# Ordering of the ScalarE squared-row statistics that feed the RMS norms

A Trainium2 kernel in raw Bass, reviewed for correctness before it was run.

## The reference

~~~python
import math
import jax, jax.numpy as jnp
from jax import lax
import numpy as np
D_MODEL = 2048
BATCH = 1
SEQ = 256
DEPTH = 2
N_MIXERS = 2
RMS_EPS = 1e-6
LN_EPS = 1e-5
CONV_WIDTH = 31
DA_HEADS = 8
DA_HEAD_DIM = D_MODEL // (2 * DA_HEADS)
DA_V_DIM = 2 * DA_HEAD_DIM
ROPE_THETA = 500000.0
ROT_DIM = DA_HEAD_DIM // 4
Q_BLOCK = 128
D_FF = 5504
FFN_CONV_WIDTH = 3
N_CONF = (DEPTH + 1) // 2
N_ATTN = DEPTH // 2
kernel_name = "hybrid_conformer_diffattn_convffn"
def rms_norm(x, g):
    xf = x.astype(jnp.float32)
    y = xf * lax.rsqrt(jnp.mean(xf * xf, axis=-1, keepdims=True) + RMS_EPS)
    return y.astype(x.dtype) * g
def layer_norm(x, g, b):
    xf = x.astype(jnp.float32)
    mu = jnp.mean(xf, axis=-1, keepdims=True)
    var = jnp.mean(jnp.square(xf - mu), axis=-1, keepdims=True)
    y = (xf - mu) * lax.rsqrt(var + LN_EPS)
    return y.astype(x.dtype) * g + b
def causal_dwconv(x, w, b):
    k = w.shape[0]
    c = x.shape[-1]
    y = lax.conv_general_dilated(
        x, w[:, None, :].astype(x.dtype), window_strides=(1,),
        padding=[(k - 1, 0)], dimension_numbers=("NWC", "WIO", "NWC"),
        feature_group_count=c)
    return y + b
def partial_rope(x, positions):
    half = ROT_DIM // 2
    inv_freq = ROPE_THETA ** (-jnp.arange(half, dtype=jnp.float32) / half)
    ang = positions.astype(jnp.float32)[..., None] * inv_freq
    cos = jnp.cos(ang)[:, :, None, :]
    sin = jnp.sin(ang)[:, :, None, :]
    xr = x[..., :ROT_DIM].astype(jnp.float32)
    x1, x2 = xr[..., :half], xr[..., half:]
    rot = jnp.concatenate([x1 * cos - x2 * sin, x2 * cos + x1 * sin], axis=-1)
    return jnp.concatenate([rot.astype(x.dtype), x[..., ROT_DIM:]], axis=-1)
def conformer_conv(x, w_in, b_in, dw, dw_b, ln_g, ln_b, w_out, b_out):
    h = x @ w_in + b_in
    a, gate = jnp.split(h, 2, axis=-1)
    h = a * jax.nn.sigmoid(gate)
    h = causal_dwconv(h, dw, dw_b)
    h = jax.nn.silu(layer_norm(h, ln_g, ln_b))
    return h @ w_out + b_out
def diff_attention(x, positions, w_qkv, lq1, lk1, lq2, lk2, subln_g, w_o, layer_idx):
    b, s, _ = x.shape
    qkv = x @ w_qkv
    q, k, v = jnp.split(qkv, [2 * DA_HEADS * DA_HEAD_DIM, 4 * DA_HEADS * DA_HEAD_DIM], axis=-1)
    q = q.reshape(b, s, 2 * DA_HEADS, DA_HEAD_DIM)
    k = k.reshape(b, s, 2 * DA_HEADS, DA_HEAD_DIM)
    v = v.reshape(b, s, DA_HEADS, DA_V_DIM)
    q = partial_rope(q, positions) * (DA_HEAD_DIM ** -0.5)
    k = partial_rope(k, positions)
    lam_init = 0.8 - 0.6 * math.exp(-0.3 * layer_idx)
    lam = (jnp.exp(jnp.sum(lq1.astype(jnp.float32) * lk1.astype(jnp.float32)))
           - jnp.exp(jnp.sum(lq2.astype(jnp.float32) * lk2.astype(jnp.float32)))
           + lam_init)
    n_blk = s // Q_BLOCK
    q_blocks = q.reshape(b, n_blk, Q_BLOCK, 2 * DA_HEADS, DA_HEAD_DIM).transpose(1, 0, 2, 3, 4)
    key_idx = jnp.arange(s)
    neg = jnp.finfo(jnp.float32).min
    def one_block(args):
        qi, blk = args
        sc = jnp.einsum("bqhd,bkhd->bhqk", qi, k).astype(jnp.float32)
        q_idx = blk * Q_BLOCK + jnp.arange(Q_BLOCK)
        mask = key_idx[None, :] <= q_idx[:, None]
        sc = jnp.where(mask, sc, neg)
        p = jax.nn.softmax(sc, axis=-1).reshape(b, DA_HEADS, 2, Q_BLOCK, s)
        a = p[:, :, 0] - lam * p[:, :, 1]
        return jnp.einsum("bhqk,bkhe->bqhe", a.astype(v.dtype), v)
    o = lax.map(one_block, (q_blocks, jnp.arange(n_blk)))
    o = o.transpose(1, 0, 2, 3, 4).reshape(b, s, DA_HEADS, DA_V_DIM)
    o = rms_norm(o, subln_g) * (1.0 - lam_init)
    return o.reshape(b, s, DA_HEADS * DA_V_DIM) @ w_o
def conv_ffn(x, w_gate, w_up, dw, dw_b, w_down):
    g = causal_dwconv(x @ w_gate, dw, dw_b)
    return (jax.nn.silu(g) * (x @ w_up)) @ w_down
def setup_inputs(seed: int = 0) -> dict:
    key = jax.random.key(seed)
    ks = jax.random.split(key, 32)
    f32 = jnp.float32
    D, F = D_MODEL, D_FF
    def nrm(k, shape, scale):
        return jax.random.normal(k, shape, f32) * scale
    x = jax.random.normal(ks[0], (BATCH, SEQ, D), f32)
    positions = jnp.broadcast_to(jnp.arange(SEQ, dtype=jnp.int32)[None, :], (BATCH, SEQ))
    return {
        "x": x,
        "positions": positions,
        "norm_mix": 1.0 + nrm(ks[1], (DEPTH, D), 0.01),
        "norm_ffn": 1.0 + nrm(ks[2], (DEPTH, D), 0.01),
        "norm_final": 1.0 + nrm(ks[3], (D,), 0.01),
        "conv_w_in": nrm(ks[4], (N_CONF, D, 2 * D), D ** -0.5),
        "conv_b_in": nrm(ks[5], (N_CONF, 2 * D), 0.01),
        "conv_dw": nrm(ks[6], (N_CONF, CONV_WIDTH, D), CONV_WIDTH ** -0.5),
        "conv_dw_b": nrm(ks[7], (N_CONF, D), 0.01),
        "conv_ln_g": 1.0 + nrm(ks[8], (N_CONF, D), 0.01),
        "conv_ln_b": nrm(ks[9], (N_CONF, D), 0.01),
        "conv_w_out": nrm(ks[10], (N_CONF, D, D), D ** -0.5),
        "conv_b_out": nrm(ks[11], (N_CONF, D), 0.01),
        "attn_w_qkv": nrm(ks[12], (N_ATTN, D, 2 * DA_HEADS * DA_HEAD_DIM * 2 + DA_HEADS * DA_V_DIM), D ** -0.5),
        "attn_lq1": nrm(ks[13], (N_ATTN, DA_HEAD_DIM), 0.1),
        "attn_lk1": nrm(ks[14], (N_ATTN, DA_HEAD_DIM), 0.1),
        "attn_lq2": nrm(ks[15], (N_ATTN, DA_HEAD_DIM), 0.1),
        "attn_lk2": nrm(ks[16], (N_ATTN, DA_HEAD_DIM), 0.1),
        "attn_subln_g": 1.0 + nrm(ks[17], (N_ATTN, DA_V_DIM), 0.01),
        "attn_w_o": nrm(ks[18], (N_ATTN, DA_HEADS * DA_V_DIM, D), (DA_HEADS * DA_V_DIM) ** -0.5),
        "ffn_w_gate": nrm(ks[19], (DEPTH, D, F), D ** -0.5),
        "ffn_w_up": nrm(ks[20], (DEPTH, D, F), D ** -0.5),
        "ffn_dw": nrm(ks[21], (DEPTH, FFN_CONV_WIDTH, F), FFN_CONV_WIDTH ** -0.5),
        "ffn_dw_b": nrm(ks[22], (DEPTH, F), 0.01),
        "ffn_w_down": nrm(ks[23], (DEPTH, F, D), F ** -0.5),
    }
def reference(x, positions, norm_mix, norm_ffn, norm_final,
              conv_w_in, conv_b_in, conv_dw, conv_dw_b, conv_ln_g, conv_ln_b,
              conv_w_out, conv_b_out,
              attn_w_qkv, attn_lq1, attn_lk1, attn_lq2, attn_lk2, attn_subln_g, attn_w_o,
              ffn_w_gate, ffn_w_up, ffn_dw, ffn_dw_b, ffn_w_down):
    for i in range(DEPTH):
        h = rms_norm(x, norm_mix[i])
        j = i // N_MIXERS
        if i % N_MIXERS == 0:
            mix = conformer_conv(h, conv_w_in[j], conv_b_in[j], conv_dw[j], conv_dw_b[j],
                                 conv_ln_g[j], conv_ln_b[j], conv_w_out[j], conv_b_out[j])
        else:
            mix = diff_attention(h, positions, attn_w_qkv[j], attn_lq1[j], attn_lk1[j],
                                 attn_lq2[j], attn_lk2[j], attn_subln_g[j], attn_w_o[j], i)
        x = x + mix
        h = rms_norm(x, norm_ffn[i])
        x = x + conv_ffn(h, ffn_w_gate[i], ffn_w_up[i], ffn_dw[i], ffn_dw_b[i], ffn_w_down[i])
    return rms_norm(x, norm_final)
_drawn_inputs = setup_inputs
def setup_inputs(seed=0):
    import zlib
    import numpy as np
    out = dict(_drawn_inputs(seed))
    spreads = {}
    factors = {'norm_mix': 5.653,
     'norm_ffn': 6.009,
     'norm_final': 34.613,
     'conv_b_in': 5.719,
     'conv_ln_g': 5.95,
     'conv_ln_b': 5.543,
     'conv_b_out': 9.286,
     'attn_lq1': 64.0,
     'attn_lk1': 51.52,
     'attn_subln_g': 64.0,
     'ffn_dw_b': 8.0,
     'conv_dw_b': 6.0,
     'attn_lq2': 5.556,
     'attn_lk2': 6.058}
    for name, (base, spread) in spreads.items():
        noise = np.random.default_rng([zlib.crc32(name.encode()), seed]).standard_normal(out[name].shape)
        drawn = base * np.exp(spread * noise) if base else spread * noise
        out[name] = __import__('jax').numpy.asarray(drawn.astype(out[name].dtype))
    for name, factor in factors.items():
        out[name] = (out[name] * factor).astype(out[name].dtype)
    return out
~~~

## The kernel before

This version failed with a data race:

~~~text
RaceCondition: Single-core race (core 0)
WRITE(sb_square) without proper synchronization with prior op WRITE(sb_square) which is Activation instruction #15, but this WRITE is only synchronized with Activation instructions through #12.
Prior Instruction I-661 : ACT Activation wait:S[x_loaded0]>=16 out=[dt.float32@sb_square_set:[[512, 128], [1, 512]], dt.float32@sb_sq_parts_set:[[40, 128], [1, 1]]] in=[dt.float32@sb_resid_set:[[4096, 128], [1, 512]], 0, 1, 0] func=ActivationFunctionType.Square  update:S[squared]++1
Current Instruction I-662 : ACT Activation out=[dt.float32@sb_square_set:[[512, 128], [1, 512]], dt.float32@sb_sq_parts_set+4:[[40, 128], [1, 1]]] in=[dt.float32@sb_resid_set+2048:[[4096, 128], [1, 512]], 0, 1, 0] func=ActivationFunctionType.Square  update:S[squared]++1
~~~

Parts that the change does not touch are left out, as marked.

~~~python
from contextlib import ExitStack
import numpy as np
import concourse.bass as bass
from concourse import mybir
P = 128
F32 = mybir.dt.float32
F32R = mybir.dt.float32r
I32 = mybir.dt.int32
ALU = mybir.AluOpType
ACT = mybir.ActivationFunctionType
AX = mybir.AxisListType
HEADS = 8
ROPE_THETA = 500000.0
RMS_EPS = 1e-6
LN_EPS = 1e-5
LAMBDA_INIT = 0.8 - 0.6 * float(np.exp(-0.3))
X_PARTS = 4
STAGES = 4
PIECES = 4
BANKS = 4
BLOCK_TILES = 16
PI_INT = int("3243F6A8885A308D313198A2E03707344A4093822299F31D0082EFA98EC4E6C89", 16)
# ... lines 23 to 48 left out
def trunk(nc, x_in, positions, norm_mix, norm_ffn, norm_final, conv_w_in, conv_b_in, conv_dw, conv_dw_b,
          conv_ln_g, conv_ln_b, conv_w_out, conv_b_out, attn_w_qkv, attn_lq1, attn_lk1, attn_lq2, attn_lk2,
          attn_subln_g, attn_w_o, ffn_w_gate, ffn_w_up, ffn_dw, ffn_dw_b, ffn_w_down, rope_rows, out):
    _, T, D = x_in.shape
    F = ffn_w_gate.shape[2]
    TAPS = conv_dw.shape[1]
    FTAPS = ffn_dw.shape[1]
    KD, KF, TB = D // P, F // P, T // P
    PAD, FPAD = TAPS - 1, FTAPS - 1
    SCALE = float(P) ** -0.5
    ROT = 32
    assert T == 256 and TB == 2 and KD == 16 and D == HEADS * 2 * P and F % P == 0 and KF % 2 == 1
    WIDE = 4 * P
    KB = BLOCK_TILES // 4
    CH = D // WIDE
    ND = (KF + KB - 1) // KB
    NB = {"conv_out": KD // KB, "down0": ND, "v": KD // KB, "wo": KD // KB, "down1": ND}
    B, C = {}, {}
    blocks = units = 0
    for name, nb, ncks in [("conv_in", 2 * KD, 2 * KD), ("conv_out", CH * KD // KB, CH * TB), ("up0", 2 * KF, 2 * KF),
                           ("down0", CH * ND, CH * TB), ("qk", 2 * KD, 2 * KD), ("v", CH * KD // KB, CH * TB),
                           ("wo", CH * KD // KB, CH * TB), ("up1", 2 * KF, 2 * KF), ("down1", CH * ND, CH * TB)]:
        B[name], C[name] = blocks, units
        blocks, units = blocks + nb, units + ncks
    BLOCKS = blocks
    SHORT = {B[name] + ND * c + ND - 1 for name in ("down0", "down1") for c in range(CH)}
# ... lines 75 to 78 left out
    PE_TAPS = TAPS // 2
    AHEAD = TAPS - 4
    CONSTS = 6
# ... lines 82 to 85 left out
    GATE = {"up0": 0, "up1": KF}
    ACTED = {"up0": KD, "up1": KD + KF}
    BATCH = 4
# ... lines 89 to 93 left out
    STAT = {name: n for n, name in enumerate(["input", "conv_out", "down0", "wo", "down1"])}
    with ExitStack() as ctx:
        def sb(name, shape, dt=F32, stack=ctx):
            return stack.enter_context(nc.sbuf_tensor("sb_" + name, shape, dt))
        def sem(name):
            return ctx.enter_context(nc.semaphore(name))
# ... lines 100 to 121 left out
        square = sb("square", [P, WIDE])
        sq_parts = sb("sq_parts", [P, len(STAT), TB, CH])
        sq_sum = sb("sq_sum", [P, len(STAT), TB])
        row_scale = sb("row_scale", [P, len(STAT), TB])
# ... lines 126 to 165 left out
        probs = sb("probs", [P, 3 * P], stack=attn_mem)
        negl = sb("negl", [P, 3 * P], stack=attn_mem)
        maxes = sb("maxes", [P, 4], stack=attn_mem)
        biases = sb("biases", [P, 4], stack=attn_mem)
        sums = sb("sums", [P, 4], stack=attn_mem)
        recips = sb("recips", [P, 4], stack=attn_mem)
        lam_rec = sb("lam_rec", [P, 2], stack=attn_mem)
        table = sb("table", [P, T], stack=attn_mem)
        sin_r = sb("sin_r", [ROT, T], stack=attn_mem)
        v_tok = sb("v_tok", [P, 2, TB, 4 * P], stack=attn_mem)
        o_sq = sb("o_sq", [P, 2, 2 * T], stack=attn_mem)
        o_sum = sb("o_sum", [P, 2, T], stack=attn_mem)
        o_rms = sb("o_rms", [P, 2, T], stack=attn_mem)
        o_n = sb("o_n", [P, 2, 2 * T], stack=attn_mem)
        attn_mem.close()
        hidden = sb("hidden", [P, KF, 2 * T], F32R)
        acc = ctx.enter_context(nc.psum_tensor("acc", [P, BANKS, 2 * T], F32))
        aux = ctx.enter_context(nc.psum_tensor("aux", [P, 4, 2 * T], F32))
        landed = [sem(f"landed{s}") for s in range(STAGES)]
        x_loaded = [sem(f"x_loaded{h}") for h in range(X_PARTS)]
        par_d_loaded, par_c_loaded, par_f_loaded, rope_loaded, lam_loaded, stored = map(
            sem, ["par_d_loaded", "par_c_loaded", "par_f_loaded", "rope_loaded", "lam_loaded", "stored"])
        hi_ready, lo_ready, pieces_done = map(sem, ["hi_ready", "lo_ready", "pieces_done"])
        evacuated = sem("evacuated")
        corr_ready = sem("corr_ready")
        gate_ready, gate_acted = sem("gate_ready"), sem("gate_acted")
        value_ready, operand_hi, operand_ready = map(sem, ["value_ready", "operand_hi", "operand_ready"])
        squared, sq_ready, root_ready, diag_row_ready, stat_ready, rms_ready = map(
            sem, ["squared", "sq_ready", "root_ready", "diag_row_ready", "stat_ready", "rms_ready"])
        resid_turned = sem("resid_turned")
        bias_loaded, gain_loaded, gained, const_ready = map(sem, ["bias_loaded", "gain_loaded", "gained", "const_ready"])
        consts_ready = sem("consts_ready")
        par_turned, par_kept = sem("par_turned"), sem("par_kept")
        x_turned, x_acted, x_scaled = map(sem, ["x_turned", "x_acted", "x_scaled"])
        diag_ready, last_gated, last_taps, first_conv, shift_ready, deviated, dev_squared, dev_added, ln_ready, ln_root, ln_scaled, ln_silu = map(
            sem, ["diag_ready", "last_gated", "last_taps", "first_conv", "shift_ready", "deviated", "dev_squared", "dev_added", "ln_ready", "ln_root", "ln_scaled",
                  "ln_silu"])
        qk_ready, scored, biased, exped, prob_ready, prob_turned, prob_kept = map(
            sem, ["qk_ready", "scored", "biased", "exped", "prob_ready", "prob_turned", "prob_kept"])
        o_ready, o_squared, o_summed, o_stat, o_root, o_normed = map(
            sem, ["o_ready", "o_squared", "o_summed", "o_stat", "o_root", "o_normed"])
        angle_ready, angle_abs, angle_acted, lam_summed, lam_exped = map(
            sem, ["angle_ready", "angle_abs", "angle_acted", "lam_summed", "lam_exped"])
        row_scaled = [sem(f"row_scaled{b}") for b in range(TB)]
        dve_step, pool_step = sem("dve_step"), sem("pool_step")
        def tiled(w):
            return w.rearrange("(k p) (c n) -> p k c n", p=P, n=P)
        def rows_of(w):
            return w.rearrange("(k p) c -> p k c", p=P)
        w_in_v, w_qkv_v = map(tiled, (conv_w_in[0], attn_w_qkv[0]))
        gate_v, up_v = ([tiled(w[l]) for l in range(2)] for w in (ffn_w_gate, ffn_w_up))
        w_out_r, v_r, w_o_r = rows_of(conv_w_out[0]), rows_of(attn_w_qkv[0][:, 2 * D:3 * D]), rows_of(attn_w_o[0])
        down_r = [rows_of(ffn_w_down[l]) for l in range(2)]
        block = ctx.enter_context(nc.Block())
        @block.sync
        def _(sp):
            def load(i, n, view, k0, tiles, chunk, before="split"):
                per, first = n
                if before == "split":
                    sp.wait_ge(lo_ready, 2 * per * i + 2 * (first - STAGES) + 2 - SPLIT0)
                elif before == "used":
                    sp.wait_ge(pieces_done, 2 * per * i + 2 * (first - STAGES) + 2)
                slot = first % STAGES
                sp.dma_start(stage[:, slot, 0:tiles * P].rearrange("p (k n) -> p k n", n=P),
                             view[:, k0:k0 + tiles, chunk, :]).then_inc(landed[slot], 16)
            def conv_in_pair(i, e, before="used"):
                for g in range(2):
                    load(i, (4, 2 * e + g), w_in_v, 0, KD, 2 * i + e + (1 - g) * KD, before)
            def wide(name, view, used=0, between=None):
                for c in range(CH):
                    for j in range(NB[name]):
                        n = B[name] + NB[name] * c + j
                        if n - B[name] < used:
                            sp.wait_ge(pieces_done, 2 * (n - STAGES) + 2)
                        else:
                            sp.wait_ge(lo_ready, 2 * (n - STAGES) + 2 - SPLIT0)
                        sp.dma_start(stage[:, n % STAGES, 0:WIDE * depth(n)].rearrange("p (k n) -> p k n", n=WIDE),
                                     view[:, KB * j:KB * j + depth(n), WIDE * c:WIDE * (c + 1)]
                                     ).then_inc(landed[n % STAGES], 16)
                    if between and c == 0:
                        between()
            def up_turn(i, base, layer, pairs=2):
                for e in range(pairs):
                    load(i, (4, base + 2 * e), gate_v[layer], 0, KD, 2 * i + e)
                    load(i, (4, base + 2 * e + 1), up_v[layer], 0, KD, 2 * i + e)
            def up(base, layer):
                with sp.Fori(0, KF // 2) as i:
                    up_turn(i, base, layer)
                up_turn(KF // 2, base, layer, 1)
            width = D // X_PARTS
            for h in range(X_PARTS):
                sp.dma_start(resid[:, :, h * width:(h + 1) * width],
                             x_in[0].rearrange("(b p) d -> p b d", p=P)[:, :, h * width:(h + 1) * width]
                             ).then_inc(x_loaded[h], 16)
            conv_in_pair(0, 0, None)
            sp.dma_start(rows_t[:, :], conv_dw[0]).then_inc(par_c_loaded, 16)
            at = 0
            for v in (conv_dw_b, conv_ln_g, conv_ln_b, attn_subln_g):
                v = v[0].rearrange("(c p) -> c p", p=P)
                sp.dma_start(rows_c[at:at + v.shape[0], :], v).then_inc(par_c_loaded, 16)
                at += v.shape[0]
            for n, v in enumerate((attn_lq1, attn_lq2, attn_lk1, attn_lk2)):
                sp.dma_start(lam_rows[:, n, :], v[0:1, :].to_broadcast([P, P])).then_inc(lam_loaded, 16)
            conv_in_pair(0, 1, None)
            for layer in range(2):
                sp.dma_start(rows_f[layer * KF:(layer + 1) * KF, 0:FTAPS, :],
                             ffn_dw[layer].rearrange("k (c p) -> c k p", p=P)).then_inc(par_f_loaded, 16)
                sp.dma_start(rows_f[layer * KF:(layer + 1) * KF, FTAPS, :],
                             ffn_dw_b[layer].rearrange("(c p) -> c p", p=P)).then_inc(par_f_loaded, 16)
            sp.dma_start(bias_rows[:, :], conv_b_out[0:1, :].to_broadcast([P, D])).then_inc(bias_loaded, 16)
            with sp.Fori(1, KD // 2) as i:
                for e in range(2):
                    conv_in_pair(i, e)
            wide("conv_out", w_out_r, STAGES)
            up(B["up0"], 0)
            wide("down0", down_r[0])
            with sp.Fori(0, HEADS) as i:
                for j in range(4):
                    load(i, (4, B["qk"] + j), w_qkv_v, 0, KD, 2 * i + j % 2 + j // 2 * KD)
            wide("v", v_r)
            wide("wo", w_o_r)
            up(B["up1"], 1)
            def load_gain():
                sp.wait_ge(pieces_done, 2 * B["down1"])
                sp.dma_start(gain_rows[:, :], norm_final.rearrange("(b d) -> b d", b=1).to_broadcast([P, D])
                             ).then_inc(gain_loaded, 16)
            wide("down1", down_r[1], between=load_gain)
            out_v = out[0].rearrange("(b p) d -> b p d", p=P)
            for h, cols in enumerate((slice(D - WIDE, D), slice(0, D - WIDE))):
                for b in range(TB):
                    sp.wait_ge(row_scaled[b], h + 1)
                    sp.dma_start(out_v[b][:, cols], resid[:, b, cols]).then_inc(stored, 16)
            sp.wait_ge(stored, 16 * 2 * TB)
        @block.gpsimd
        def _(pool):
            nc.gpsimd.memset(ident[:, :], 0.0).then_inc(consts_ready, 1)
            nc.gpsimd.memset(mask[:, :, :], 0.0).then_inc(consts_ready, 1)
            nc.gpsimd.memset(ones[:, :], 1.0).then_inc(consts_ready, 1)
            pool.wait_ge(consts_ready, 3)
            nc.gpsimd.affine_select(out=ident[:, :], in_=ident[:, :], compare_op=ALU.not_equal, fill=1.0, base=0,
                                    pattern=[[-1, P]], channel_multiplier=1).then_inc(consts_ready, 1)
            for b in (0, 2):
                nc.gpsimd.affine_select(out=mask[:, b, :], in_=mask[:, b, :], compare_op=ALU.is_ge,
                                        fill=-3.0e38, base=0, pattern=[[-1, P]],
                                        channel_multiplier=1).then_inc(consts_ready, 1)
            own = Steps(pool, pool_step)
            ang, quot = sin_t, cos_t
            MAGIC = 1.5 * 2.0 ** 23
            PIECE_COUNT, SCALES = 5, (18, 9, 0)
            own.turn(0, 2 + len(SCALES) * (2 + 2 * PIECE_COUNT) + 1)
            pool.wait_ge(rope_loaded, 32)
            own.mark(nc.gpsimd.tensor_copy(quot[:, :], pos_i[:, :]))
            own.wait()
            own.mark(nc.gpsimd.tensor_scalar(ang[:, :], quot[:, :], rope_c[:, 0:1], None, ALU.mult))
            own.wait()
            for s in SCALES:
                own.mark(nc.gpsimd.tensor_scalar(quot[:, :], ang[:, :], float(2.0 ** -s / (2 * np.pi)), MAGIC,
                                                 ALU.mult, ALU.add))
                own.wait()
                own.mark(nc.gpsimd.tensor_scalar(quot[:, :], quot[:, :], MAGIC, None, ALU.subtract))
                own.wait()
                for c in two_pi_pieces(s, PIECE_COUNT):
                    own.mark(nc.gpsimd.tensor_scalar(turns_2pi[:, :], quot[:, :], -c, None, ALU.mult))
                    own.wait()
                    own.mark(nc.gpsimd.tensor_tensor(ang[:, :], ang[:, :], turns_2pi[:, :], ALU.add))
                    own.wait()
            own.mark(nc.gpsimd.tensor_scalar(ang[:, :], ang[:, :], float(np.float32(3.1415925)),
                                             float(np.float32(-3.1415925)), ALU.min, ALU.max))
            own.wait()
            nc.gpsimd.tensor_scalar(quot[:, :], ang[:, :], -1.0, None, ALU.mult).then_inc(angle_ready, 1)
            own.done()
        @block.scalar
        def _(act):
            at = 0
            for v in (norm_mix.rearrange("l (c p) -> (l c) p", p=P), norm_ffn.rearrange("l (c p) -> (l c) p", p=P),
                      conv_b_in[0].rearrange("(c p) -> c p", p=P)):
                act.dma_start(rows_d[at:at + v.shape[0], :], v).then_inc(par_d_loaded, 16)
                at += v.shape[0]
            act.dma_start(rope_c[:, :], rope_rows).then_inc(rope_loaded, 16)
            act.dma_start(pos_i[:, :], positions[0:1, :].to_broadcast([ROT, T])).then_inc(rope_loaded, 16)
            def warm_up(func):
                nc.scalar.activation(warm[:, :], const[:, 0:1], func)
            def hi(i, n, h, free=True):
                per, first = n
                size, off = columns(first)[h], h * columns(first)[0]
                if h == 0:
                    act.wait_ge(landed[first % STAGES], 16 * (per // STAGES * i + first // STAGES + 1))
                if free:
                    act.wait_ge(pieces_done, 2 * per * i + 2 * first + h + 1 - PIECES)
                nc.scalar.activation(w_hi[:, (2 * first + h) % PIECES, 0:size],
                                     stage[:, first % STAGES, off:off + size], ACT.Copy).then_inc(hi_ready, 1)
            def copy_corr(i, base_block, block_n, chunk_n, corr_n):
                act.wait_ge(pieces_done, 2 * 4 * i + 2 * (base_block + block_n) + 2)
                nc.scalar.activation(corr[:, chunk_n % BANKS, :], acc[:, chunk_n % BANKS, T:2 * T],
                                     ACT.Copy).then_inc(corr_ready, 1)
            def operand(i, dst, src, scale, oper):
                nc.scalar.activation(dst, src, ACT.Copy, scale=scale).then_inc(operand_hi, 1)
            def squares(n, c, unit0):
                for b in range(TB):
                    act.wait_ge(evacuated, BANKS + unit0 + TB * c + b + 1)
                    nc.scalar.activation(square[:, :], resid[:, b, WIDE * c:WIDE * (c + 1)], ACT.Square,
                                         accum_out=sq_parts[:, n, b, c:c + 1]).then_inc(squared, 1)
            def rms_root(n):
                act.wait_ge(sq_ready, n + 1)
                nc.scalar.activation(row_scale[:, n, :], sq_sum[:, n, :], ACT.Sqrt, bias=const[:, 0:1],
                                     scale=1.0 / D).then_inc(root_ready, 1)
            act.wait_ge(par_kept, 1)
            act.wait_ge(const_ready, 3)
            warm_up(ACT.Square)
            for c in range(0, KD, 2):
                act.wait_ge(x_turned, c + 1)
                nc.scalar.activation(x_op[:, c, :], aux[:, c % BANKS, 0:T], ACT.Copy,
                                     scale=par_d[:, c:c + 1]).then_inc(x_acted, 1)
            for c in range(CH):
                act.wait_ge(x_loaded[c], 16)
                for b in range(TB):
                    nc.scalar.activation(square[:, :], resid[:, b, WIDE * c:WIDE * (c + 1)], ACT.Square,
                                         accum_out=sq_parts[:, 0, b, c:c + 1]).then_inc(squared, 1)
            act.wait_ge(lam_summed, 1)
            nc.scalar.activation(lam_exp[:, :], lam_sum[:, :], ACT.Exp).then_inc(lam_exped, 1)
            def dev_square(c, j):
                act.wait_ge(deviated, c + 1)
                act.wait_ge(dev_added, c + 1)
                nc.scalar.activation(dev_sq[:, j, :], conv[:, c, :], ACT.Square).then_inc(dev_squared, 1)
            def conv_in_turn(i, first):
                for e in range(2):
                    if not first:
                        dev_square(2 * i + e - 2, e)
                    elif e == 0:
                        rms_root(STAT["input"])
                    act.wait_ge(evacuated, 4 * i + 2 * e + 1 + BANKS)
                    nc.scalar.activation(acted[:, e, :], scaled[:, 0, :], ACT.Sigmoid,
                                         bias=par_d[:, bass.ds(5 * KD + 2 * i + e, 1)]).then_inc(gate_acted, 1)
            conv_in_turn(0, True)
            with act.Fori(1, KD // 2 - 1) as i:
                conv_in_turn(i, False)
            for k in range(PE_TAPS):
                ins = nc.scalar.activation(diagonals[:, k * P:(k + 1) * P], ident[:, :], ACT.Copy,
                                           scale=taps[:, KD - 1, TAPS - PE_TAPS + k:TAPS - PE_TAPS + k + 1])
            ins.then_inc(diag_ready, 1)
            conv_in_turn(KD // 2 - 1, False)
            act.wait_ge(angle_abs, 1)
            nc.scalar.activation(cos_t[:, :], cos_t[:, :], ACT.Sin, bias=const[0:ROT, 2:3],
                                 scale=-1.0).then_inc(angle_acted, 1)
            nc.scalar.activation(sin_t[:, :], sin_t[:, :], ACT.Sin, scale=rope_c[:, 1:2]).then_inc(angle_acted, 1)
            for b in range(2):
                for h in range(2):
                    hi(0, (4, B["conv_out"] + b), h, free=False)
            for e in range(2):
                dev_square(KD - 2 + e, e)
            act.wait_ge(ln_ready, 1)
            nc.scalar.activation(ln_var[:, :], ln_var[:, :], ACT.Sqrt, bias=const[:, 1:2]).then_inc(ln_root, 1)
            for b in range(KD // BATCH):
                act.wait_ge(ln_scaled, b + 1)
                for c in range(BATCH * b, BATCH * (b + 1)):
                    nc.scalar.activation(conv[:, c, :], conv[:, c, :], ACT.Silu,
                                         bias=par_c[:, 2 * KD + c:2 * KD + c + 1],
                                         scale=par_c[:, KD + c:KD + c + 1]).then_inc(ln_silu, 1)
                act.wait_ge(ln_silu, BATCH * (b + 1))
                nc.scalar.activation(conv_op[:, BATCH * b:BATCH * (b + 1), 0:T], conv[:, BATCH * b:BATCH * (b + 1), :],
                                     ACT.Copy).then_inc(operand_hi, 1)
            def norm_hi(n, c, gain):
                for f in range(4):
                    k = 4 * c + f
                    act.wait_ge(resid_turned, 4 * CH * (n - 1) + k + 1)
                    operand(0, normed[:, k, 0:T], aux[:, f, 0:T], par_d[:, gain * KD + k:gain * KD + k + 1], 0)
            def project(name, gain):
                n = STAT[name]
                for c in range(CH):
                    for j in range(NB[name]):
                        m = B[name] + NB[name] * c + j
                        if j == 0 and c > 0:
                            squares(n, c - 1, C[name])
                        if m + 2 < BLOCKS:
                            hi(0, (0, m + 2), 0)
                        if j == 0 and c > 0 and gain is not None:
                            norm_hi(n, c - 1, gain)
                        if m + 2 < BLOCKS:
                            hi(0, (0, m + 2), 1)
                        if c == CH - 1 and j == 0:
                            warm_up(ACT.Sqrt)
                squares(n, CH - 1, C[name])
                if gain is not None:
                    norm_hi(n, CH - 1, gain)
                rms_root(n)
            def hidden_high(i, name, e):
                act.wait_ge(value_ready, GATE[name] + 2 * i + e + 1)
                operand(i, hidden[:, 2 * i + e, 0:T], acted[:, e, :], 1.0, 0)
            def up_turn(i, name, layer, first=None, pairs=2):
                for e in range(pairs):
                    n = B[name] + 2 * e
                    f = 2 * i + e
                    hi(i, (4, n + 2), 0)
                    copy_corr(i, B[name], 2 * e, C[name] + 2 * e, 0)
                    if e == 1:
                        hidden_high(i, name, 0)
                    elif first is None:
                        hidden_high(i - 1, name, 1)
                    hi(i, (4, n + 2), 1)
                    hi(i, (4, n + 3), 0)
                    act.wait_ge(gate_ready, GATE[name] + 2 * i + e + 1)
                    nc.scalar.activation(acted[:, e, :], scaled[:, e, :], ACT.Silu,
                                         bias=par_f[:, layer, bass.ds(FTAPS * KF + f, 1)]).then_inc(gate_acted, 1)
                    copy_corr(i, B[name], 2 * e + 1, C[name] + 2 * e + 1, 0)
                    hi(i, (4, n + 3), 1)
            def up(name, layer, before):
                up_turn(0, name, layer, before)
                warm_up(ACT.Silu)
                with act.Fori(1, KF // 2) as i:
                    up_turn(i, name, layer)
                up_turn(KF // 2, name, layer, pairs=1)
                hidden_high(KF // 2, name, 0)
            project("conv_out", 2)
            up("up0", 0, "conv_out")
            project("down0", 1)
            def exps(i):
                for e in range(2):
                    for b in range(TB):
                        if e == 0 and b == 0:
                            act.wait_ge(biased, i)
                        lo, up_ = (0, P) if b == 0 else (P, 3 * P)
                        nc.scalar.activation(expo[:, e, lo:up_], score[:, e, lo:up_], ACT.Exp,
                                             bias=biases[:, 2 * e + b:2 * e + b + 1], scale=SCALE,
                                             accum_out=sums[:, 2 * e + b:2 * e + b + 1]).then_inc(exped, 1)
            def keep_probs(i):
                act.wait_ge(prob_turned, i)
                nc.scalar.activation(probs_t[:, i - 1, :], aux[:, 2, 0:3 * P], ACT.Copy).then_inc(prob_kept, 1)
            def qk_turn(i, before):
                for j in range(4):
                    hi(i, (4, B["qk"] + j + 2), 0)
                    copy_corr(i, B["qk"], j, C["qk"] + j, 0)
                    hi(i, (4, B["qk"] + j + 2), 1)
                    if j == 1 and before:
                        exps(i)
                    if j == 3 and before:
                        keep_probs(i)
            qk_turn(0, False)
            warm_up(ACT.Exp)
            with act.Fori(1, HEADS) as i:
                qk_turn(i, True)
            def root_of(i, e):
                act.wait_ge(o_stat, 2 * i + e + 1)
                nc.scalar.activation(o_rms[:, e, :], aux[:, 3, e * T:(e + 1) * T], ACT.Sqrt, bias=const[:, 0:1],
                                     scale=1.0 / (2 * P)).then_inc(o_root, 1)
            def squares_of(i, e):
                act.wait_ge(o_ready, 2 * i + e + 1)
                nc.scalar.activation(o_sq[:, e, :], aux[:, 1 + e, :], ACT.Square).then_inc(o_squared, 1)
            def heads_hi(i, e):
                act.wait_ge(o_normed, 2 * i + e + 1)
                for v in range(2):
                    operand(i, heads_op[:, 4 * i + 2 * e + v, 0:T], o_n[:, e, v * T:(v + 1) * T],
                            subln[:, v:v + 1], 0)
            def v_turn(i, first):
                for j in range(4):
                    hi(0, (0, B["v"] + 4 * i + j + 2), 0)
                    hi(0, (0, B["v"] + 4 * i + j + 2), 1)
                    if first and j == 1:
                        exps(HEADS)
                    elif first and j == 3:
                        keep_probs(HEADS)
                    elif j == 0 and not first:
                        squares_of(i - 1, 0)
                    elif j == 1 and not first:
                        root_of(i - 1, 0)
                        squares_of(i - 1, 1)
                    elif j == 2 and not first:
                        root_of(i - 1, 1)
                        heads_hi(i - 1, 0)
                    elif j == 3 and not first:
                        heads_hi(i - 1, 1)
            v_turn(0, True)
            warm_up(ACT.Sqrt)
            for i in range(1, CH):
                v_turn(i, False)
            last = CH - 1
            squares_of(last, 0)
            root_of(last, 0)
            squares_of(last, 1)
            heads_hi(last, 0)
            root_of(last, 1)
            heads_hi(last, 1)
            project("wo", 3)
            up("up1", 1, "wo")
            project("down1", None)
            act.wait_ge(rms_ready, len(STAT))
            act.wait_ge(gained, TB * (CH - 1))
            rows = resid[:, 0, 0:D - WIDE]
            nc.scalar.activation(rows, rows, ACT.Copy, scale=row_scale[:, STAT["down1"], 0:1]).then_inc(row_scaled[0], 1)
        @block.vector
        def _(dve):
            own = Steps(dve, dve_step)
            def lo(i, n, h):
                per, first = n
                size, off = columns(first)[h], h * columns(first)[0]
                dve.wait_ge(hi_ready, 2 * per * i + 2 * first + h + 1 - SPLIT0)
                slot = (2 * first + h) % PIECES
                nc.vector.tensor_tensor(w_lo[:, slot, 0:size], stage[:, first % STAGES, off:off + size],
                                        w_hi[:, slot, 0:size].bitcast(F32), ALU.subtract).then_inc(lo_ready, 1)
            def chunk_sum(dst, i, chunk_n, corr_n):
                dve.wait_ge(corr_ready, 4 * i + corr_n + 1)
                nc.vector.tensor_tensor(dst, acc[:, chunk_n % BANKS, 0:T], corr[:, chunk_n % BANKS, :],
                                        ALU.add).then_inc(evacuated, 1)
                dve.wait_ge(evacuated, 4 * i + chunk_n + 1 + BANKS)
            def low_part(dst, src, scale, count):
                dve.wait_ge(operand_hi, count)
                nc.vector.scalar_tensor_tensor(out=dst[:, T:2 * T], in0=src, scalar=scale,
                                               in1=dst[:, 0:T].bitcast(F32), op0=ALU.mult,
                                               op1=ALU.subtract).then_inc(operand_ready, 1)
            def row_squares(n):
                dve.wait_ge(squared, TB * CH * (n + 1))
                nc.vector.tensor_reduce(sq_sum[:, n, :], sq_parts[:, n, :, :], AX.X, ALU.add).then_inc(sq_ready, 1)
            def row_scales(n, last=False):
                dve.wait_ge(root_ready, n + 1)
                nc.vector.reciprocal(row_scale[:, n, :], row_scale[:, n, :]).then_inc(rms_ready, 1)
                dve.wait_ge(rms_ready, n + 1)
                if not last:
                    for b in range(TB):
# ... lines 583 to 763 left out
            def regain(c):
                dve.wait_ge(gain_loaded, 16)
                dve.wait_ge(squared, TB * (CH * STAT["down1"] + c + 1))
                for b in range(TB):
                    cols = resid[:, b, WIDE * c:WIDE * (c + 1)]
                    nc.vector.tensor_tensor(cols, cols, gain_rows[:, WIDE * c:WIDE * (c + 1)],
                                            ALU.mult).then_inc(gained, 1)
            def project(name, gain, bias=False):
                if bias:
                    own.turn(0, TB * CH)
                for c in range(CH):
                    for j in range(NB[name]):
                        m = B[name] + NB[name] * c + j
# ... lines 777 to 788 left out
                    if c == 0 and bias:
                        own.wait()
                        own.done()
                evict(name, CH - 1)
                row_squares(STAT[name])
                if gain is not None:
                    norm_low(name, CH - 1, gain)
            def hidden_low(i, name, e):
                low_part(hidden[:, 2 * i + e, :], acted[:, e, :], 1.0, OPER[name] + 2 * i + e + 1)
# ... lines 798 to 917 left out
            MAXIMA, COMBINE = 2 + 4, 2 + 2
# ... lines 919 to 988 left out
            for b in range(TB):
                cols = resid[:, b, D - WIDE:D]
                nc.vector.scalar_tensor_tensor(out=cols, in0=cols, scalar=row_scale[:, STAT["down1"], b:b + 1],
                                               in1=gain_rows[:, D - WIDE:D], op0=ALU.mult,
                                               op1=ALU.mult).then_inc(row_scaled[b], 1)
            dve.wait_ge(gained, TB * (CH - 1))
            rows = resid[:, 1, 0:D - WIDE]
            nc.vector.tensor_scalar(rows, rows, row_scale[:, STAT["down1"], 1:2], None,
                                    ALU.mult).then_inc(row_scaled[1], 1)
        @block.tensor
        def _(pe):
# ... lines 1000 to 1052 left out
            def project(name, operand, tiles, arrivals, between=None, turn=True):
                for c in range(CH):
                    wide_chunk(name, c, operand, tiles, arrivals if c == 0 else (),
                               (lambda: turn_resid(name, c - 1)) if c > 0 and turn else None,
# ... lines 1057 to 1138 left out
            def up(name, before):
                arrivals = [(0, OPER[name] - 4)] + [(KD - 4 + f, OPER[name] - 3 + f) for f in range(4)]
                block_mm(0, 4, B[name], C[name], normed, arrivals, lambda: turn_resid(before, CH - 1))
                stat(STAT[before])
                for j in range(1, 4):
# ... lines 1144 to 1167 left out
            def qk_turn(i, before):
                for j in range(4):
                    halfway = {1: lambda: scores(i), 3: lambda: turn_probs(i)}.get(j) if before else None
                    arrivals = ()
                    if j == 0 and not before:
                        halfway = lambda: turn_resid("down0", CH - 1)
                        arrivals = [(0, OPER["attn"] - 4)] + [(KD - 4 + f, OPER["attn"] - 3 + f) for f in range(4)]
                    block_mm(i, 4, B["qk"] + j, C["qk"] + j, normed, arrivals, halfway)
# ... lines 1176 to 1243 left out
_OUT = (1, 256, 2048)
_NAMES = ["x", "positions", "norm_mix", "norm_ffn", "norm_final", "conv_w_in", "conv_b_in", "conv_dw", "conv_dw_b",
          "conv_ln_g", "conv_ln_b", "conv_w_out", "conv_b_out", "attn_w_qkv", "attn_lq1", "attn_lk1", "attn_lq2",
          "attn_lk2", "attn_subln_g", "attn_w_o", "ffn_w_gate", "ffn_w_up", "ffn_dw", "ffn_dw_b", "ffn_w_down"]
def kernel(**inputs):
# ... lines 1249 to 1254 left out
    arrays["in_rope_rows"] = np.stack([np.tile(frequency, 2), np.repeat([-1.0, 1.0], half)], 1).astype(np.float32)
    args = [nc.dram_tensor(k, a.shape, mybir.dt.from_np(a.dtype), kind="ExternalInput").ap()
            for k, a in arrays.items()]
    out = nc.dram_tensor("out_dram", _OUT, F32, kind="ExternalOutput").ap()
# ... lines 1259 to 1262 left out
~~~

## The change

ScalarE computes the row sums of squares for every RMS norm of `resid`, one 512-column chunk and one token block at a time. The elementwise result goes to a single scratch tile, `square`, and the sums go to `sq_parts`. Each square now waits until the one before it has finished, by counting the `squared` semaphore that those instructions already increment. The aim is to order the repeated writes of the scratch tile, both in the input statistics and in the statistics taken after each projection, without spending another buffer.

~~~diff
--- before.py
+++ after.py
@@ -362,8 +362,9 @@
                 nc.scalar.activation(dst, src, ACT.Copy, scale=scale).then_inc(operand_hi, 1)
             def squares(n, c, unit0):
                 for b in range(TB):
                     act.wait_ge(evacuated, BANKS + unit0 + TB * c + b + 1)
+                    act.wait_ge(squared, TB * (CH * n + c) + b)
                     nc.scalar.activation(square[:, :], resid[:, b, WIDE * c:WIDE * (c + 1)], ACT.Square,
                                          accum_out=sq_parts[:, n, b, c:c + 1]).then_inc(squared, 1)
             def rms_root(n):
                 act.wait_ge(sq_ready, n + 1)
@@ -378,8 +379,10 @@
                                      scale=par_d[:, c:c + 1]).then_inc(x_acted, 1)
             for c in range(CH):
                 act.wait_ge(x_loaded[c], 16)
                 for b in range(TB):
+                    if c or b:
+                        act.wait_ge(squared, TB * c + b)
                     nc.scalar.activation(square[:, :], resid[:, b, WIDE * c:WIDE * (c + 1)], ACT.Square,
                                          accum_out=sq_parts[:, 0, b, c:c + 1]).then_inc(squared, 1)
             act.wait_ge(lam_summed, 1)
             nc.scalar.activation(lam_exp[:, :], lam_sum[:, :], ACT.Exp).then_inc(lam_exped, 1)
~~~

## The check

The check is the build for the chip, then a run in the instruction-level simulator with its race detector on. The run must end, and the outputs must be finite and agree with the reference within bounds. The ways it can end:

A. it passes
B. a data race: two accesses to the same memory (SBUF, PSUM or DRAM) that nothing orders, a PSUM bank conflict among them
C. a semaphore race: a wait that different increments can meet, or an increment or clear that is not ordered with a wait and can change what the wait sees
D. deadlock or hang: instructions wait on each other for ever, whether the build finds the cycle, the simulator stops, or the run times out
E. NaN or inf turns up in an output or on the way
F. wrong values: finite, but they differ from the reference by more than the check allows
G. a read of memory that was never written or still holds another tile's data, or an access out of bounds
H. the build refuses the kernel: no space, an operand or instruction that the hardware rules do not allow, or a check of the builder such as low-precision accumulation
I. the chip stops the program with an error

## The review, before the run

**The scratch tile.** In the code shown, only ScalarE writes `square`, and nothing reads it. The hazard is therefore one ScalarE write after another. Issue order on one engine is not completion. The Trainium skill's "VectorE: DVE Perf Modes" page shows the same for VectorE, where consecutive dependent instructions need a semaphore. The detector in the earlier report applies that rule to ScalarE.

**Counts, input loop.** CH = 2048/512 = 4 and TB = 2, so `squared` ends this loop at 8. At (c, b) exactly 2c + b squares precede. `act.wait_ge(squared, TB * c + b)` names that number: 1 at (0,1), 2 at (1,0), 7 at (3,1). The first square has no predecessor, so `if c or b` skips nothing that is needed.

**Counts, projections.** `TB * (CH * n + c) + b` is 8n + 2c + b.
- conv_out (n=1) waits for 8 to 15, down0 16 to 23, wo 24 to 31, down1 32 to 39.
- `project` calls `squares` for c = 0, 1, 2 inside its loop and for c = 3 after it, in the order of `STAT`. Each wait therefore equals the number of earlier squares.
- No call lies inside a `Fori`, so no wait needs a trip-dependent value.

**Semaphore and deadlock.** Only these ScalarE instructions increment `squared`, in queue order, so no other increment can meet the new waits. Each wait names an instruction already issued on the same queue. That earlier square needs nothing from later ScalarE work, so no cycle arises.

**Consumers.** `row_squares` waits for `TB * CH * (n + 1)`, the complete set for n. `regain` waits for 32 + 2(c + 1) before it changes `resid` in place, so both blocks of chunk c have been squared. The `sq_parts` columns are distinct per (n, b, c).

**Inputs.** `X_PARTS` is 4, so each `x_loaded[c]` covers the 512 columns being squared. Later squares keep the `evacuated` wait.

**Other ScalarE reuse, checked where visible.**
- `dev_sq` is guarded by `dev_added`.
- The copy that follows the in-place Silu waits on `ln_silu`.
- Reuse of `corr` goes through `pieces_done`, whose producer should depend on the bank's evacuation. Those lines are left out.
- The `warm` writes are far apart, with cross-engine round trips between them.

**Shapes and numerics.** Operands, dtypes, allocation and arithmetic are unchanged. Waits cannot change the sums.

**Least trusted place: the epilogue.** `row_scaled[0]` has two producers. VectorE increments it after the last 512 columns of block 0 (`.then_inc(row_scaled[b], 1)`). ScalarE increments it after the first 1536 columns (`.then_inc(row_scaled[0], 1)`).

ScalarE waits only for `rms_ready` at 5 and `gained` at 6. Both precede VectorE's `scalar_tensor_tensor` in program order, so neither wait orders the two increments.

SP waits for `row_scaled[b]` >= h + 1, then stores the last 512 columns at value 1. On paper ScalarE's increment could meet that wait.

In time it should not. The VectorE instruction covers 512 elements at 0.96 GHz, about 0.53 µs plus overhead. The ScalarE one covers 1536 at 1.2 GHz, about 1.28 µs plus overhead. The stored values should be right, but a strict semaphore check could still object. `row_scaled[1]` has VectorE as its only producer.

**What stays open.** The earlier run stopped at the second square, so most of the program was not exercised in that version. Most VectorE and TensorE code is not shown. The visible code is otherwise careful about same-engine order, for example the `evacuated` self-wait in `chunk_sum` and the `Steps` helper. That suggests the missing order on `square` was isolated. The epilogue concern is not closed by any line. It is weighed as the main risk rather than the expected result, since this change touches only the statistics.

Chances: A 56%, B 13%, C 21%, D 2%, E 1%, F 4%, G 1%, H 1%, I 1%.

Forecast: A.

## The result

The version failed with a semaphore race.

~~~text
SemaphoreRace: SP (I-531) waits for semaphore $171 row_scaled0 >= 1, which can be met by DVE (I-4851) (incremented it to 1) and also by Activation (I-2171) (incremented it to 2): on hardware the wait may pass after either.
~~~

## The repair

A later version passed the same check. Against the failing version:

~~~diff
--- before.py
+++ after.py
@@ -201,18 +201,19 @@
             sem, ["diag_ready", "last_gated", "last_taps", "first_conv", "shift_ready", "deviated", "dev_squared", "dev_added", "ln_ready", "ln_root", "ln_scaled",
                   "ln_silu"])
         qk_ready, scored, biased, exped, prob_ready, prob_turned, prob_kept = map(
             sem, ["qk_ready", "scored", "biased", "exped", "prob_ready", "prob_turned", "prob_kept"])
         o_ready, o_squared, o_summed, o_stat, o_root, o_normed = map(
             sem, ["o_ready", "o_squared", "o_summed", "o_stat", "o_root", "o_normed"])
         angle_ready, angle_abs, angle_acted, lam_summed, lam_exped = map(
             sem, ["angle_ready", "angle_abs", "angle_acted", "lam_summed", "lam_exped"])
         row_scaled = [sem(f"row_scaled{b}") for b in range(TB)]
+        tail_scaled = [sem(f"tail_scaled{b}") for b in range(TB)]
         dve_step, pool_step = sem("dve_step"), sem("pool_step")
         def tiled(w):
             return w.rearrange("(k p) (c n) -> p k c n", p=P, n=P)
         def rows_of(w):
             return w.rearrange("(k p) c -> p k c", p=P)
         w_in_v, w_qkv_v = map(tiled, (conv_w_in[0], attn_w_qkv[0]))
         gate_v, up_v = ([tiled(w[l]) for l in range(2)] for w in (ffn_w_gate, ffn_w_up))
         w_out_r, v_r, w_o_r = rows_of(conv_w_out[0]), rows_of(attn_w_qkv[0][:, 2 * D:3 * D]), rows_of(attn_w_o[0])
         down_r = [rows_of(ffn_w_down[l]) for l in range(2)]
@@ -285,21 +286,21 @@
             wide("v", v_r)
             wide("wo", w_o_r)
             up(B["up1"], 1)
             def load_gain():
                 sp.wait_ge(pieces_done, 2 * B["down1"])
                 sp.dma_start(gain_rows[:, :], norm_final.rearrange("(b d) -> b d", b=1).to_broadcast([P, D])
                              ).then_inc(gain_loaded, 16)
             wide("down1", down_r[1], between=load_gain)
             out_v = out[0].rearrange("(b p) d -> b p d", p=P)
-            for h, cols in enumerate((slice(D - WIDE, D), slice(0, D - WIDE))):
+            for scaled_rows, cols in ((tail_scaled, slice(D - WIDE, D)), (row_scaled, slice(0, D - WIDE))):
                 for b in range(TB):
-                    sp.wait_ge(row_scaled[b], h + 1)
+                    sp.wait_ge(scaled_rows[b], 1)
                     sp.dma_start(out_v[b][:, cols], resid[:, b, cols]).then_inc(stored, 16)
             sp.wait_ge(stored, 16 * 2 * TB)
         @block.gpsimd
         def _(pool):
             nc.gpsimd.memset(ident[:, :], 0.0).then_inc(consts_ready, 1)
             nc.gpsimd.memset(mask[:, :, :], 0.0).then_inc(consts_ready, 1)
             nc.gpsimd.memset(ones[:, :], 1.0).then_inc(consts_ready, 1)
             pool.wait_ge(consts_ready, 3)
             nc.gpsimd.affine_select(out=ident[:, :], in_=ident[:, :], compare_op=ALU.not_equal, fill=1.0, base=0,
@@ -987,19 +988,19 @@
             own.done()
             project("wo", 3)
             up("up1", 1, "wo")
             project("down1", None)
             row_scales(STAT["down1"], True)
             for b in range(TB):
                 cols = resid[:, b, D - WIDE:D]
                 nc.vector.scalar_tensor_tensor(out=cols, in0=cols, scalar=row_scale[:, STAT["down1"], b:b + 1],
                                                in1=gain_rows[:, D - WIDE:D], op0=ALU.mult,
-                                               op1=ALU.mult).then_inc(row_scaled[b], 1)
+                                               op1=ALU.mult).then_inc(tail_scaled[b], 1)
             dve.wait_ge(gained, TB * (CH - 1))
             rows = resid[:, 1, 0:D - WIDE]
             nc.vector.tensor_scalar(rows, rows, row_scale[:, STAT["down1"], 1:2], None,
                                     ALU.mult).then_inc(row_scaled[1], 1)
         @block.tensor
         def _(pe):
             def block_mm(i, blocks_per_turn, block_n, chunk_n, operand, arrivals=(), halfway=None):
                 bank = chunk_n % BANKS
                 pe.wait_ge(evacuated, 4 * i + chunk_n + 1)
~~~

## Which parts matter

Each of these was run through the same check:

- only the part of the repair at lines 210 to 210 (from `dve_step, pool_step = sem("dve_step"), sem("pool_step")`) of the failing version: failed with a semaphore race, as before
- the repair without its part at lines 294 to 296 (from `for h, cols in enumerate((slice(D - WIDE, D), slice(0, D - WIDE))):`) of the failing version: failed with a data race ("RaceCondition: Single-core race (core 0) / READ(sb_resid) without proper synchronization with prior op WRITE(sb_resid) which is DVE instruction #2487, but this READ is only synchronized with DVE instructions through #2486. The current op is SDMA packets on HWDGE queue of SP (qSPDynamicHW) engines 0,1,2,3,4,5,6,7,8,9,10,11,12,13,14,15 (#391 on engine 0). / Prior Instruction I-4851 : DVE TensorScalarPtr wait:S[rms_ready]>=5 out=[dt.float32@sb_resid_set+1536:[[4096, 128], [1, 512]]] in=[dt.float32@sb_resid_set+1536:[[4096, 128], [1, 512]], dt.float32@sb_row")
- the repair without its part at lines 996 to 996 (from `op1=ALU.mult).then_inc(row_scaled[b], 1)`) of the failing version: deadlocked ("DeadlockException: Deadlock detected! / simulate(): machine quiescent with 5 timeline(s) still parked — deadlock: /   core 0 I-10078: parked on SemWait { wait: SyncWait { sync_type: semaphore, id: 97, ant_name: Some("barrier_Pool_Activation_PE_DVE_SP_release"), wait_mode: sem_ge_imm, wait_value: Some(1), wait_reg: None }, receive_overhead_ns: 4 }")

## Why

The fault lies in the epilogue, where two engines increment `row_scaled[0]`. VectorE does so after scaling the last 512 columns of block 0, through `op1=ALU.mult).then_inc(row_scaled[b], 1)`. ScalarE does so after scaling the first 1536 columns, through `.then_inc(row_scaled[0], 1)`.

SP reads the semaphore as a position in a sequence. In its first trip, h = 0 and b = 0, `sp.wait_ge(row_scaled[b], h + 1)` asks for 1, and the store that follows sends columns 1536 to 2047 of block 0. That is correct only if VectorE's increment comes first.

Nothing enforces that order. ScalarE's last instruction waits for `act.wait_ge(rms_ready, len(STAT))`, which is 5, and `act.wait_ge(gained, TB * (CH - 1))`, which is 6. VectorE's tail instruction itself waits for `S[rms_ready]>=5`. Once both ScalarE waits are met, the two instructions can run side by side, and either can raise the semaphore to 1. In this run VectorE (I-4851) raised it to 1 and ScalarE (I-2171) to 2, and the tool reports that the wait can be met by either. The trip h = 1 asks for 2 and needs both increments, so its order did no damage.

The change did not write these lines. Its own waits count correctly, and the repaired version, which keeps them, passes. They cleared the race on `square`, and this fault was reported next.

The repair has three parts that work together:
- It declares one `tail_scaled` semaphore per block.
- VectorE's tail instruction increments `tail_scaled[b]`.
- SP waits for `tail_scaled[b]` >= 1 before the tail store and for `row_scaled[b]` >= 1 before the other store.

After that, `row_scaled[0]` has only ScalarE's increment, `row_scaled[1]` only VectorE's, and each `tail_scaled[b]` only VectorE's. Each store waits on the instruction that wrote its columns, so this is a cure and not a way to quiet the checker.

The runs of parts confirm it:
- The declaration alone leaves the semaphore race.
- Without the SP part, SP still waits on `row_scaled`, which for block 0 now only ScalarE raises. The tail store then reads `resid` while ordered only through VectorE instruction #2486, and the writer is #2487 (I-4851). Its offset of 1536 with 512 columns is the tail of block 0. This shows that ScalarE's increment does not cover the tail write.
- Without the VectorE part, nothing increments `tail_scaled`. SP's wait for `tail_scaled[0]` >= 1 stands before its stores and before the end of the block. No instruction in any engine's code supplies the increment, so SP never arrives. The printed message counts five parked timelines and names one, parked on a barrier's release; that SP is held at `tail_scaled[0]` is read from the code.

Neither the SP part nor the VectorE part is idle, and both use the name that the declaration introduces. One thing is not settled: whether the checker would have objected to `row_scaled[1]`, both of whose increments come from VectorE. The repair separates that pair too; the smaller version that splits only block 0 was not run.

## On a chip

It could do harm: if ScalarE's increment lands first, SP can store columns 1536 to 2047 of block 0 before VectorE has finished scaling them, and the output would then be wrong with no error; this rests on the code and on the tool's words that the wait "may pass after either". It would probably be rare: by the Trainium skill's "ScalarE: Activation LUTs" page a 1536-element activation with one per-partition operand takes about 1.56 µs, while the shorter 512-element VectorE instruction should finish sooner if both start at about the same time, and in the simulated run VectorE was first. No chip run is shown.

## The review in hindsight

The review named the cause exactly, with both producers and SP's wait at value 1, and then chose A over C (21%).

Two steps went wrong. The first was "In time it should not." That compared durations of about 0.53 µs and 1.28 µs. The estimate agreed with the run, where VectorE came first, and the review added that a strict check could still object; but durations order nothing, so the estimate should not have lowered the weight of C. The review had already established that ScalarE's two waits do not cover VectorE's tail instruction, and with two producers and a wait for 1 that meets the definition of a wait that different increments can satisfy.

The second was "It is weighed as the main risk rather than the expected result, since this change touches only the statistics." It assumed that untouched code had been checked before. The review itself noted that the earlier run stopped at the second square, so that run gave the epilogue no clean result.

`sp.wait_ge(row_scaled[b], h + 1)` beside the two `then_inc` lines on different engines, with ScalarE's two waits that do not cover VectorE's tail instruction, was enough to expect this failure before any run. The count of the new `squared` waits was right.

## What to carry to other kernels

For each semaphore, list every instruction that increments it. If two engines do, a wait below the full total does not by itself say which one has finished, unless another wait orders the increments; give each event its own semaphore. Expected durations do not supply that order. When an earlier run stopped at a fault near the start, review the whole program after the fix, because code the change does not touch may never have been checked.
